# A change to a kernel

A Trainium2 kernel in raw Bass. Each change is traced through the code before it is run; then its result is given, and at the end why.

## The inputs

From the reference program:

~~~python
D_MODEL = 1024
BATCH = 1
SEQ = 256
DEPTH = 2
CTX_LEN = 256
GRID_W = 64
N_MIXERS = 2
N_HGRN = (DEPTH + 1) // 2
N_MAMBA = DEPTH // 2
EPS = 1e-6
HG_HEADS = 8
HG_KDIM = 128
HG_VDIM = D_MODEL // HG_HEADS
HG_KEY = HG_HEADS * HG_KDIM
HG_CHUNK = 16
HG_IN = 3 * HG_KEY + 2 * D_MODEL
HG_SPLITS = [HG_KEY, HG_KEY + D_MODEL, 2 * HG_KEY + D_MODEL, 3 * HG_KEY + D_MODEL]
MB_EXPAND = 2
MB_INNER = MB_EXPAND * D_MODEL
MB_HEADDIM = 64
MB_HEADS = MB_INNER // MB_HEADDIM
MB_GROUPS = 8
MB_HPG = MB_HEADS // MB_GROUPS
MB_STATE = 128
MB_GN = MB_GROUPS * MB_STATE
MB_CONV = 3
MB_CONV_CH = MB_INNER + 2 * MB_GN
MB_CHUNK = 64
MB_IN = MB_INNER + MB_CONV_CH + 2 * MB_HEADS
D_FF = 2816
kernel_name = 'hybrid_hgrn2_mamba2_prefix_dit'
_drawn_inputs = setup_inputs
def setup_inputs(seed: int = 0) -> dict:
    key = jax.random.key(seed)
    ks = jax.random.split(key, 24)
    nrm = lambda k, shape, s: jax.random.normal(k, shape, jnp.float32) * s
    D = D_MODEL
    dt0 = jnp.exp(jax.random.uniform(ks[15], (N_MAMBA, 2, MB_HEADS), jnp.float32)
                  * (math.log(0.1) - math.log(0.001)) + math.log(0.001))
    return {
        'x': nrm(ks[0], (BATCH, SEQ, D), 1.0),
        'c': nrm(ks[1], (BATCH, D), 1.0),
        'ctx': nrm(ks[2], (BATCH, CTX_LEN, D), 1.0),
        'c_ctx': nrm(ks[3], (D,), 1.0),
        'ada_w': nrm(ks[4], (DEPTH, D, 6 * D), D ** -0.5),
        'ada_b': nrm(ks[5], (DEPTH, 6 * D), 0.02),
        'pre_norm': 1.0 + nrm(ks[6], (DEPTH, 2, D), 0.05),
        'post_norm': 1.0 + nrm(ks[7], (DEPTH, 2, D), 0.05),
        'hg_w_in': nrm(ks[8], (N_HGRN, D, HG_IN), D ** -0.5),
        'hg_w_out': nrm(ks[9], (N_HGRN, D, D), D ** -0.5),
        'hg_norm': 1.0 + nrm(ks[10], (N_HGRN, D), 0.05),
        'hg_lb_logits': nrm(ks[11], (2, N_HGRN + 1, HG_KEY), 0.5),
        'mb_w_in': nrm(ks[12], (N_MAMBA, D, MB_IN), D ** -0.5),
        'mb_conv_w': nrm(ks[13], (N_MAMBA, MB_CONV, MB_CONV_CH), MB_CONV ** -0.5),
        'mb_conv_b': nrm(ks[14], (N_MAMBA, MB_CONV_CH), 0.02),
        'mb_dt_bias': dt0 + jnp.log(-jnp.expm1(-dt0)),
        'mb_a_log': jnp.log(jax.random.uniform(ks[16], (N_MAMBA, 2, MB_HEADS), jnp.float32, 1.0, 16.0)),
        'mb_d': 1.0 + nrm(ks[17], (N_MAMBA, MB_HEADS), 0.1),
        'mb_norm': 1.0 + nrm(ks[18], (N_MAMBA, MB_INNER), 0.05),
        'mb_w_out': nrm(ks[19], (N_MAMBA, MB_INNER, D), MB_INNER ** -0.5),
        'ffn_w_up': nrm(ks[20], (DEPTH, D, 2 * D_FF), D ** -0.5),
        'ffn_conv_w': nrm(ks[21], (DEPTH, 3, 3, D_FF), 1.0 / 3.0),
        'ffn_conv_b': nrm(ks[22], (DEPTH, D_FF), 0.02),
        'ffn_w_down': nrm(ks[23], (DEPTH, D_FF, D), D_FF ** -0.5),
    }
def setup_inputs(seed=0):
    import zlib
    import numpy as np
    out = dict(_drawn_inputs(seed))
    spreads = {}
    factors = {'mb_conv_b': 6.017, 'mb_d': 19.395, 'ffn_conv_b': 5.205}
    for name, (base, spread) in spreads.items():
        noise = np.random.default_rng([zlib.crc32(name.encode()), seed]).standard_normal(out[name].shape)
        drawn = base * np.exp(spread * noise) if base else spread * noise
        out[name] = jnp.asarray(drawn.astype(out[name].dtype))
    for name, factor in factors.items():
        out[name] = (out[name] * factor).astype(out[name].dtype)
    return out
~~~

## The kernel

This version passes the check below. Parts that the changes do not touch are left out, as marked.

~~~python
from contextlib import ExitStack
import concourse.bass as bass
from concourse import mybir
F32 = mybir.dt.float32
F32R = mybir.dt.float32r
U32 = mybir.dt.uint32
ALU = mybir.AluOpType
ACT = mybir.ActivationFunctionType
P = 128
D = 1024
SEQ = 256
T = 2 * SEQ
KT = D // P
EPS = 1e-6
SUB = 1024
SLOTS = 4
HEADS = 8
CH = 32
# ... lines 19 to 24 left out
FT = FF // P
FH = (12, 10)
CLAMP = 2.0 ** 62
# ... lines 28 to 33 stand in the diff
    def __call__(self, ins):
        self.n += 1
        ins.then_inc(self.sem, 1)
        return self.n
    def wait(self, n=None):
        self.eng.wait_ge(self.sem, self.n if n is None else n)
class PsumPlan:
    def __init__(self, ready, freed):
        self.ready, self.freed = ready, freed
        self.index, self.prev, self.by, self.last = {}, {}, {}, {}
        self.total, self.count = 0, {e: 0 for e in freed}
        self.filled, self.read = 0, {e: 0 for e in freed}
    def add(self, key, bank, by):
        self.prev[key] = self.last.get(bank)
        self.total += 1
        self.index[key] = (self.total, bank)
        self.count[by] += 1
        self.by[key] = (by, self.count[by])
        self.last[bank] = key
    def hold(self, key, bank, by):
        self.prev[key] = self.last.get(bank)
        self.index[key] = (None, bank)
        self.count[by] += 1
        self.by[key] = (by, self.count[by])
        self.last[bank] = key
    def loop(self, fills, reads):
        before = (self.total, dict(self.count))
        self.total += fills
        for by, n in reads.items():
            self.count[by] += n
# ... lines 64 to 68 left out
    def done(self, ins, key):
        self.filled += 1
        assert self.index[key][0] == self.filled, key
        ins.then_inc(self.ready, 1)
# ... lines 73 to 76 left out
    def wait_emptied(self, eng, key):
        by, n = self.by[key]
        eng.wait_ge(self.freed[by], n)
    def bank(self, key):
        return self.index[key][1]
    def wait_free(self, pe, key):
        if self.prev[key] is not None:
            by, n = self.by[self.prev[key]]
            pe.wait_ge(self.freed[by], n)
    def wait_ready(self, eng, key):
        eng.wait_ge(self.ready, self.index[key][0])
    def wait_empty(self, eng):
        for by, n in self.count.items():
            if n:
                eng.wait_ge(self.freed[by], n)
def rows(*groups):
    at, out = 0, {}
# ... lines 94 to 100 left out
def program(nc, a, out):
# ... lines 102 to 109 left out
    xT = sb(ctx, "xT", [P, KT, T])
    yT = sb(ctx, "yT", [P, KT, T])
# ... lines 112 to 114 left out
    whp = sb(ctx, "wh", [P, PAD + SLOTS * SUB], F32R)
# ... lines 116 to 119 left out
    gsc = sb(ctx, "gsc", [P, 2, 2, KT, 2])
# ... lines 121 to 124 left out
    sq = sb(ctx, "sq", [P, 2, T])
# ... lines 126 to 134 left out
    bank = [ctx.enter_context(nc.psum_tensor(f"bank{i}", [P, 512], F32)) for i in range(8)]
# ... lines 136 to 212 left out
    plan = PsumPlan(psum_ready, {"act": sem("psum_freed_by_act"), "dve": sem("psum_freed_by_dve")})
# ... lines 214 to 217 left out
    LATE = ada_start[HEADS]
# ... lines 219 to 245 left out
        G, S = h < HEADS, 0 <= p < HEADS
# ... lines 247 to 322 left out
        G, S, Q = g < GROUPS, 0 <= p < GROUPS, q >= 0
# ... lines 324 to 386 left out
    subs, done_at, lo_of, at = [], [], [], {}
    lo_count = {"dve": 0, "pool": 0}
    def sub(key, n, c, src, done, by="dve"):
        at[key] = len(subs)
# ... lines 391 to 435 left out
    w_landed = [sem(f"w_landed{i}") for i in range(SLOTS)]
    w_hi = sem("w_hi")
    w_lo = {"dve": sem("w_lo_dve"), "pool": sem("w_lo_pool")}
    def wait_sub(eng, n):
        by, count = lo_of[n]
        eng.wait_ge(w_lo[by], count)
# ... lines 442 to 480 left out
    act_step, dve_step, pool_step = sem("act_step"), sem("dve_step"), sem("pool_step")
# ... lines 482 to 497 left out
        r, n, done = PROWS[name], src.shape[0], 0
# ... lines 499 to 504 left out
    def ada_half(n, half):
# ... lines 506 to 510 left out
        if n == LATE + 6:
            rows = rows_out[:, :, :].rearrange("p a (b c) -> p (a b) c", b=2)
# ... lines 513 to 519 left out
    def slot(w, n, lo=0, hi=SUB):
        down = (WH_DOWN if w is whp else WL_DOWN) if n >= SHIFTED else 0
        c = PAD + n % SLOTS * SUB - down
        return w[:, c + lo:c + hi]
# ... lines 524 to 528 left out
    def _(sp):
        def load_params():
            for slot, r, k, src in pdma:
                sp.dma_start(prow[r:r + k, slot, :], src).then_inc(p_landed, 16)
# ... lines 533 to 536 left out
        def load(n):
            size, c, src = subs[n]
            if n >= SLOTS:
                wait_sub(sp, n - SLOTS)
            sp.dma_start(wraw[:, n % SLOTS, 0:size].rearrange("p (k c) -> p k c", c=c), src).then_inc(w_landed[n % SLOTS], 16)
        def load_ada(n):
            l, c = ada_order[n] // 12, 512 * (ada_order[n] % 12)
            user = n - 2 if n <= ADA_FIRST or n in (LATE + 5, LATE + 7) else n - 1
            for half in range(2):
# ... lines 546 to 554 left out
                elif user >= 0:
                    if half == 0:
                        sp.wait_ge(a_used, user + 1)
                    else:
                        plan.wait_ready(sp, ("am", user))
                raw, landed, _ = ada_half(n, half)
                sp.dma_start(raw, a["ada_w"][l][half * 512:half * 512 + 512, c:c + 512].rearrange("(k p) c -> p k c", p=P))\
                    .then_inc(landed, 16)
        for slot, r, k, src in pdma0:
            sp.dma_start(prow[r:r + k, slot, :], src).then_inc(p_landed0, 16)
# ... lines 565 to 586 left out
        after = {at["up", 0, 0, 0, 0] + 12: (LATE + 5,), at["down", 0, 1, 0, 0] + 7: (LATE + 6,), at["z", 0, 0]: (LATE + 7,),
                 at["z", 2, 0]: (LATE + 8,), at["m", 3, 1]: (LATE + 9, LATE + 10), at["m", 4, 1]: (LATE + 11,)}
# ... lines 589 to 599 left out
    def _(pool):
# ... lines 601 to 621 left out
        def part(n, i=0):
            size = subs[n][0]
            pool.wait_ge(w_hi, i * 4 + (n + 1))
            pool.tensor_tensor(slot(wlp, n, 0, size), wraw[:, n % SLOTS, 0:size], slot(whp, n, 0, size).bitcast(F32),
                               ALU.subtract).then_inc(w_lo["pool"], 1)
        def split_rest(l, w):
            for half in range(2):
                nf, t0 = FH[half], l * FT + half * FH[0]
                u0, d0 = at["up", l, half, 0, 0], at["down", l, half, 0, 0]
# ... lines 631 to 659 left out
        def y_low(n, ks):
            for k in ks:
                pool.wait_ge(hh_ready, (2 * n + 1) * KT + n * KT + k + 1)
                pool.tensor_tensor(hl[:, k, :], yT[:, k, :], hh[:, k, :].bitcast(F32), ALU.subtract).then_inc(yl_ready, 1)
        def add_square(n, m, w):
            if 1 <= m < KT - 1:
# ... lines 666 to 668 left out
                pool.tensor_tensor(sq[:, m % 2, 0:w], sq[:, m % 2, 0:w], sq[:, 1 - m % 2, 0:w], ALU.add).then_inc(sq_added, 1)
# ... lines 670 to 707 left out
    def _(act):
        step = Steps(act, act_step)
        sqx, sqy = [0], [0]
        def split_hi(n, i=0, per=0, piece=None):
            size = subs[n][0]
            act.wait_ge(w_landed[n % SLOTS], i * 16 + 16 * (n // SLOTS + 1))
            if piece is not None:
                act.wait_ge(first_piece, piece)
            elif n >= SLOTS:
                act.wait_ge(psum_ready, i * per + done_at[n - SLOTS])
            act.activation(slot(whp, n, 0, size), wraw[:, n % SLOTS, 0:size], ACT.Copy).then_inc(w_hi, 1)
        def square(m, src, n, y=False):
# ... lines 720 to 722 left out
            act.activation(sq[:, m % 2, 0:n], src, ACT.Square).then_inc(sq_ready, 1)
# ... lines 724 to 726 left out
        def rsqrt(key, n, dim, keep=None, square=None, hold=None):
# ... lines 728 to 771 left out
        def ada_rows(n):
            key = ("am", n)
            plan.wait_ready(act, key)
            if n >= 2:
                plan.wait_ready(act, ("at", n - 2))
            plan.empty(act.activation(asum[:, n % 2, :], bank[plan.bank(key)][:, :], ACT.Copy), "act", key)
# ... lines 778 to 795 left out
        for k in range(KT):
# ... lines 797 to 802 left out
            act.activation(sq4[k % 4], xT[:, k, :], ACT.Square).then_inc(first_sq, 1)
# ... lines 804 to 814 left out
        def head_square(r):
# ... lines 816 to 818 left out
            act.activation(sq[:, 0, :], bank[7][:, :], ACT.Square).then_inc(osq_ready, 1)
# ... lines 820 to 877 left out
        def y_high(ks, key):
            for k in ks:
                plan.wait_emptied(act, (key, k))
                act.activation(hh[:, k, :], yT[:, k, :], ACT.Copy).then_inc(hh_ready, 1)
# ... lines 882 to 936 left out
        def ffn_act(l, n, next_subs):
            silu_table()
            for half in range(2):
                nf = FH[half]
                u0, d0 = at["up", l, half, 0, 0], at["down", l, half, 0, 0]
# ... lines 942 to 961 left out
                def hi_copy(n, i):
                    act.wait_ge(w_hi, i * 4 + (n + 1))
                    for j in range(2):
                        act.activation(bank[6 + j][:, :], slot(whp, n, 512 * j, 512 * j + 512).bitcast(F32), ACT.Copy)\
# ... lines 966 to 972 left out
                tile(0, 0, first=True)
# ... lines 974 to 986 left out
                if half == 0:
                    r0, reads = ffp[l, half, "down"]
                    def down_tile(i, c, j0=0):
                        act.wait_ge(psum_ready, i * 2 + (r0 + c + 1))
                        act.activation(yT[:, bass.ds(i * 2 + c, 1), 0:n], bank[4 + c % 2][:, 0:n].unsqueeze(1), ACT.Copy)\
                            .then_inc(plan.freed["act"], 1)
                        for j in range(j0, 2):
                            split_hi(d0 + 2 * c + 4 + j, i, 2)
                    split_hi(d0 + 4, piece=2 * l + 1)
# ... lines 996 to 1003 left out
                else:
                    exp_ln_tables()
                    for m in range(KT):
                        if m < KT - 2:
                            for j in range(2):
                                split_hi(d0 + 2 * m + 4 + j, piece=2 * l + 2 if (m, j) == (0, 0) else None)
                        plan.wait_emptied(act, ("fy", l, m))
                        square(m, yT[:, m, 0:n], n, y=True)
                        if l == 1:
                            if m >= 2:
                                act.wait_ge(gy_used, m - 1)
                            act.activation(conv[:, m % 2, 0:n], yT[:, m, 0:n], ACT.Copy, scale=gsc[:, 1, 1, m, 0:1])\
# ... lines 1016 to 1020 left out
                                plan.empty(act.activation(rows_out[:, t, h * 512:h * 512 + 512], bank[6][:, :], ACT.Copy), "act", key)
                        if m == KT - 2 and next_subs:
# ... lines 1023 to 1041 stand in the diff
            act.activation(dst, bank[plan.bank(key)][:, 0:n], ACT.Identity, scale=prm("mb_cw", 32 + tile),
                           bias=prm("mb_cb", tile)).then_inc(centre_ready, 1)
        def decays(p, i):
# ... lines 1045 to 1063 left out
        for g in range(MB_GROUPS + 2):
# ... lines 1065 to 1067 left out
            if g == 0:
                split_hi(at["c", 0])
# ... lines 1070 to 1090 left out
            if G:
                if S:
                    plan.wait_ready(act, ("tx", p, 0))
                centre(g, 0, ("xs", g, 0), xf[:, 0, :], T, 2 * g)
                split_hi(at["z", g, 0])
            if g == 1:
                ada_rows(LATE + 7)
            if Q:
                act.wait_ge(yg_ready, q + 1)
                act.activation(sq[:, 0, :], yg[:, :], ACT.Square).then_inc(ygsq_ready, 1)
# ... lines 1101 to 1114 left out
            if G:
                centre(g, 2, ("b", g), bf[:, g % 2, :], T, 16 + g)
                split_hi(at["z", g, 0] + 2)
            if g == MB_GROUPS:
                ada_rows(LATE + 8)
# ... lines 1120 to 1128 left out
            if G:
                centre(g, 3, ("c", g), cf[:, g % 2, :], SEQ, 24 + g)
                split_hi(at["z", g, 0] + 3)
            if g == MB_GROUPS + 1:
                ada_rows(LATE + 9)
            if Q:
                key = ("yt", q)
                plan.wait_ready(act, key)
                yk = yT[:, :, :].rearrange("p a b -> p (a b)")
# ... lines 1138 to 1142 left out
            if G:
                silu_table()
                for key, dst in ((("xs", g, 0), xf[:, 0, :]), (("xs", g, 1), xf[:, 1, :]), (("b", g), bf[:, g % 2, :]),
                                 (("c", g), cf[:, g % 2, :])):
                    plan.wait_emptied(act, key)
                    act.activation(dst, dst, ACT.Silu).then_inc(conv_silu, 1)
# ... lines 1149 to 1152 left out
                for j in range(2):
                    split_hi(at["z", g, 0] + 4 + j)
        y_high((KT - 1,), "yt")
        for m in range(KT):
            key = ("y", 1, m)
            plan.wait_ready(act, key)
            plan.empty(act.activation(yT[:, m, 0:SEQ], bank[plan.bank(key)][:, 0:SEQ], ACT.Copy), "act", key)
            plan.wait_emptied(act, key)
            square(m, yT[:, m, 0:SEQ], SEQ, y=True)
            if m < KT - 1:
                for j in range(2):
# ... lines 1164 to 1175 stand in the diff
        plan.empty(act.activation(rstd[:, 0:2], bank[7][:, 0:2], ACT.Ln, scale=1.0 / D, bias=eps[:, 0:1]), "act", key)
        plan.wait_emptied(act, key)
        act.activation(rstd[:, 0:2], rstd[:, 0:2], ACT.Exp, scale=-0.5).then_inc(rstd_ready, 1)
    @block.vector
    def _(dve):
        step = Steps(dve, dve_step)
        V = dve
        def split_lo(n, i=0, lo=0, hi=None):
            size = subs[n][0]
            hi = size if hi is None else hi
            if lo == 0:
                dve.wait_ge(w_hi, i * 4 + (n + 1))
            s = n % SLOTS
            ins = dve.tensor_tensor(slot(wlp, n, lo, hi), wraw[:, s, lo:hi], slot(whp, n, lo, hi).bitcast(F32), ALU.subtract)
            if hi == size:
                ins.then_inc(w_lo["dve"], 1)
        def ada_add(n):
# ... lines 1193 to 1200 left out
            dst = mod[:, :, :, :].rearrange("p l j b -> p (l j) b")[:, j:j + 4, :]
            step(V.tensor_tensor(dst, ared[:, :, :], prm("ada_b", j, 4).unsqueeze(2).to_broadcast([P, 4, 2]), ALU.add))
        def ada_slot(h, slot):
            if 1 <= slot <= ada_of[h]:
                ada_add(ada_start[h] + slot - 1)
        def norm_scales(l, s, ks=slice(0, KT)):
            w = prm("pre", (2 * l + s) * KT, KT)[:, ks].unsqueeze(2).to_broadcast([P, ks.stop - ks.start, 2])
            sc = mod[:, l, (3 * s + 1) * KT + ks.start:(3 * s + 1) * KT + ks.stop, :]
            step(V.tensor_scalar(nsc[:, l, s, ks, :], sc, 1.0, None, ALU.add))
            step.wait()
            step(V.tensor_tensor(nsc[:, l, s, ks, :], nsc[:, l, s, ks, :], w, ALU.mult))
        def gate_scales(l, s):
            w = prm("post", (2 * l + s) * KT, KT).unsqueeze(2).to_broadcast([P, KT, 2])
            step(V.tensor_tensor(gsc[:, l, s, :, :], mod[:, l, (3 * s + 2) * KT:(3 * s + 3) * KT, :], w, ALU.mult))
            step.wait()
            step(V.tensor_tensor(gsq[:, l, s, :, :], gsc[:, l, s, :, :], gsc[:, l, s, :, :], ALU.mult))
        def products(i, l, s, m, n):
# ... lines 1218 to 1220 left out
            for b in range(n // SEQ):
                r = slice(b * SEQ, (b + 1) * SEQ)
                ins = V.scalar_tensor_tensor(out=B[m % 2][:, r], in0=yT[:, m, r], scalar=gsc[:, l, s, m, b:b + 1],
                                             in1=xT[:, m, r], op0=ALU.mult, op1=ALU.mult)
# ... lines 1225 to 1228 left out
            A, S = a_sums[i], sq[:, m % 2, :]
# ... lines 1230 to 1241 left out
            if 1 <= m < KT - 1:
                step.wait(product)
                V.tensor_tensor(B[m % 2][:, 0:n], B[m % 2][:, 0:n], B[1 - m % 2][:, 0:n], ALU.add).then_inc(b_added, 1)
                dve.wait_ge(a_added, KT * i + m + 1)
# ... lines 1246 to 1252 stand in the diff
            plan.wait_ready(dve, ("sb", l, s))
            plan.empty(V.tensor_tensor(u, bank[plan.bank(("sb", l, s))][:, 0:n], rstd[:, 0:n], ALU.mult), "dve", ("sb", l, s))
            plan.wait_emptied(dve, ("sb", l, s))
            step(V.scalar_tensor_tensor(out=ssx[:, 0:n], in0=u, scalar=2.0, in1=ssx[:, 0:n], op0=ALU.mult, op1=ALU.add))
            step.wait()
            plan.wait_ready(dve, ("sa", l, s))
            norms[0] += 1
            dve.wait_ge(rsq_ready, norms[0])
            plan.empty(V.tensor_tensor(w, bank[plan.bank(("sa", l, s))][:, 0:n], rsq[:, 0:n], ALU.mult), "dve", ("sa", l, s))
            plan.wait_emptied(dve, ("sa", l, s))
# ... lines 1263 to 1280 stand in the diff
                    step.wait(turned[m])
                else:
# ... lines 1283 to 1293 stand in the diff
                if m >= 2:
                    dve.wait_ge(hl_ready, KT * (i + 1) + m - 1)
                dve.wait_ge(x_new, xn[0])
                if (l, s, m) == (0, 1, 0):
                    plan.wait_ready(dve, ("am", LATE + 6))
                ins = V.tensor_tensor(tmp[:, m % 2, 0:n], xT[:, m, 0:n], bank[plan.bank(second)][:, 0:n], ALU.mult)
                if m < KT - 1:
# ... lines 1301 to 1309 stand in the diff
            if ms[0] == 0:
                rn[0] += 1
# ... lines 1312 to 1314 left out
            for m in range(ms[0], ms[-1] + 2):
                if m <= ms[-1]:
# ... lines 1317 to 1319 left out
                    step(V.tensor_tensor(t[:, 0:n], xT[:, m, 0:n], rstd[:, 0:n], ALU.mult))
# ... lines 1321 to 1350 left out
        for k in range(KT):
            if k % 2 == 0:
                plan.wait_ready(dve, ("xt", k))
                plan.empty(V.tensor_copy(xT[:, k, :], bank[plan.bank(("xt", k))][:, :]), "dve", ("xt", k))
# ... lines 1355 to 1358 left out
        for j in range(3):
            split_lo(j)
# ... lines 1361 to 1415 left out
        def y_low(k):
            dve.wait_ge(hh_ready, KT + k + 1)
            V.tensor_tensor(hl[:, k, :], yT[:, k, :], hh[:, k, :].bitcast(F32), ALU.subtract).then_inc(yl_ready, 1)
# ... lines 1419 to 1433 left out
        def gate_products(h, d):
# ... lines 1435 to 1459 left out
            mid, last = (CH // 2 - 1, CH - 1) if d == 0 else (CH // 2, 0)
# ... lines 1461 to 1471 left out
            first = 0 if d == 0 else 1
# ... lines 1473 to 1501 left out
            V.tensor_tensor(qx1[d][:, :, :], near(C[:, :], 1 - first), w1(1 - first), ALU.mult)
            V.tensor_tensor(parts(kx2[d]), far(A[:, :], first), w2(first), ALU.mult)
            V.tensor_tensor(parts(qx2[d]), far(C[:, :], 1 - first), w2(1 - first), ALU.mult)
            V.tensor_tensor(ch(B), ch(A), s[:, 2, :].unsqueeze(2).to_broadcast([P, NCH, CH]), ALU.mult).then_inc(qk_ready, 1)
            V.tensor_tensor(ch(Dd), ch(C), s[:, 1, :].unsqueeze(2).to_broadcast([P, NCH, CH]), ALU.mult).then_inc(qin_ready, 1)
        for h in range(HEADS):
            p = h - 1
            S = p >= 0
            if h:
                split_lo(5 * h + 3)
# ... lines 1512 to 1520 left out
            split_lo(5 * h + 4)
# ... lines 1522 to 1530 left out
            split_lo(5 * h + 5)
            if h == HEADS - 1:
                split_lo(5 * h + 6)
# ... lines 1534 to 1536 left out
        split_lo(at["y", 0, 3])
# ... lines 1538 to 1548 left out
        split_lo(at["y", 0, 4])
# ... lines 1550 to 1553 left out
        u0 = at["up", 0, 0, 0, 0]
        for m, pieces in enumerate(((at["y", 0, 5],), (at["y", 0, 6],), (at["y", 0, 7],), (), (u0,), (u0 + 1,), (u0 + 2,), ())):
            plan.wait_emptied(dve, ("y", 0, m))
            products(0, 0, 0, m, T)
            for w in pieces:
# ... lines 1559 to 1566 stand in the diff
                for dc in (-1, 0, 1):
                    if dr or dc:
                        ro = slice(max(0, -dr), 4 - max(0, dr))
# ... lines 1570 to 1579 left out
        def ffn_dve(l, n, next_subs):
            tp = taps(l, n)
            for half in range(2):
                nf = FH[half]
                u0, d0 = at["up", l, half, 0, 0], at["down", l, half, 0, 0]
                r0, reads = ffp[l, half, "up"]
# ... lines 1586 to 1589 left out
                def tile(i, c, first=False):
                    u = c % 2
                    up = 2 * c if half == 0 and c in (2, 3) else 2 * u
                    if first and half == 0 and l == 0:
                        split_lo(u0 + 4)
                    dve.wait_ge(conv_start, i * 2 + (t0 + c + 1))
                    for t, (row, o, src) in enumerate(tp):
                        if t:
                            dve.wait_ge(tap_done, i * (2 * per) + (c0 + c * per + t))
                        ins = V.scalar_tensor_tensor(out=o(conv[:, u, :]), in0=src(bank[up]),
# ... lines 1600 to 1602 left out
                        if t == 2 and not first:
                            product(i, c - 1)
                        if t >= 4 and c < nf - 2 and by_vector(l, half, c + 2, 0):
                            quarter(u0 + 2 * c + 4, i, c, t - 4)
                def quarter(n, i, c, j):
                    lo, copied = 256 * j, 2 * (c // 2 + 1) + (2 * ((FH[0] - 6) // 2) if half else -4)
                    dve.wait_ge(hi_copied, i * 2 + copied)
                    ins = dve.tensor_tensor(slot(wlp, n, lo, lo + 256), wraw[:, n % SLOTS, lo:lo + 256],
# ... lines 1611 to 1613 left out
                def product(i, c):
# ... lines 1615 to 1618 left out
                    up = 2 * c + 1 if half == 0 and c in (2, 3) else 2 * (c % 2) + 1
                    V.tensor_tensor(prod[:, c % 2, 0:n], bank[up][:, 0:n], gated[:, c % 2, 0:n], ALU.mult)\
                        .then_inc(psum_freed_dve, 1)
                tile(0, 0, first=True)
# ... lines 1623 to 1632 left out
                if half == 0:
                    with dve.Fori(0, KT // 2 - 1) as i:
                        for j in range(4):
                            split_lo(d0 + 4 + j, i)
# ... lines 1637 to 1639 left out
                    else:
# ... lines 1641 to 1643 left out
                        split_lo(d0 + 2 * KT)
                else:
                    for m in range(KT):
                        if m < KT - 2:
                            for j in range(2):
                                split_lo(d0 + 2 * m + 4 + j)
# ... lines 1650 to 1653 left out
                        plan.empty(V.tensor_tensor(yT[:, m, 0:n], bank[plan.bank(key)][:, 0:n], yT[:, m, 0:n], ALU.add),
                                   "dve", key)
                        plan.wait_emptied(dve, key)
                        if l == 0:
                            products(1, 0, 1, m, n)
                            if m == 0:
                                norm_scales(1, 0)
                        if m == KT - 2 and next_subs:
                            for j in range(2):
# ... lines 1663 to 1670 stand in the diff
            plan.wait_ready(dve, key)
            dve.wait_ge(mbs_landed, 64)
            plan.empty(V.tensor_scalar(u, bank[plan.bank(key)][0:64, :], mbs[:, 0:1], None, ALU.add), "dve", key)
# ... lines 1674 to 1687 left out
        def dt_sums():
# ... lines 1689 to 1701 left out
            for r, c, last in ends:
                step(V.tensor_scalar(elf[r, c], atf[r, c], -1.0, atf[r, last:last + 1], ALU.mult, ALU.add))
# ... lines 1704 to 1750 left out
        def join(p, i):
            plan.wait_emptied(dve, ("row", p, 1, i))
            rows = lambda x: x[:, :, :, :].rearrange("p j t l -> p (j t) l")
            V.copy_predicated(rows(wd[0][i]), past[:, :].unsqueeze(1).to_broadcast([P, 4, P]), rows(wd[1][i])).then_inc(seg_ready, 1)
        def weights(p, i):
# ... lines 1756 to 1760 left out
        for g in range(MB_GROUPS + 2):
# ... lines 1762 to 1779 left out
                conv_taps(g, 0, ("xs", g, 0), xf[:, 0, :], T, 2 * g)
# ... lines 1781 to 1807 left out
                conv_taps(g, 1, ("xs", g, 1), xf[:, 1, :], T, 2 * g + 1)
# ... lines 1809 to 1832 left out
            if S:
# ... lines 1834 to 1844 left out
                for i in range(2):
                    weights(p, i)
            if g == 0:
                ada_add(LATE + 5)
            if G:
# ... lines 1850 to 1853 left out
                split_lo(at["z", g, 0] + 3)
# ... lines 1855 to 1871 left out
            if G:
                for j in range(2):
                    split_lo(at["z", g, 0] + 4 + j)
# ... lines 1875 to 1878 left out
        for m in range(KT):
            for j in range(2):
                if m < KT - 1:
                    split_lo(at["m", 2, 0] + 2 * m + j)
            plan.wait_emptied(dve, ("y", 1, m))
            products(2, 1, 0, m, SEQ)
            if m == 2:
                ada_add(LATE + 9)
                step.wait()
# ... lines 1888 to 1895 stand in the diff
        for half in range(2):
            for t in range(2):
# ... lines 1898 to 1903 left out
    def _(pe):
        def gemm(dst, w, hi, lo, nk, k0=0, need=None):
            skip = dict(skip_group_check=True) if k0 else {}
            for k in range(k0, nk):
                if need is not None:
                    need(k)
                W, L = w(whp, k), w(wlp, k)
                pe.matmul(dst, W, hi(k), start=(k == 0), stop=False, **skip)
                pe.matmul(dst, W, lo(k), start=False, stop=False, **skip)
                ins = pe.matmul(dst, L, hi(k), start=False, stop=(k == nk - 1), **skip)
            return ins
        def gemm_ks(dst, w, hi, lo, nk, ks, need):
            for k in ks:
                need(k)
                W, L = w(whp, k), w(wlp, k)
                pe.matmul(dst, W, hi(k), start=(k == 0), stop=False, skip_group_check=True)
# ... lines 1920 to 1938 stand in the diff
            wait_sub(pe, n)
        def tile_w(n, c=P):
            return lambda w, k: slot(w, n + k * c // SUB, k * c % SUB, k * c % SUB + c)
        def project(key, n=T, k0=0):
            need_sub(at[key])
# ... lines 1944 to 1962 left out
        def ada_block(n):
            key = ("am", n)
            plan.wait_free(pe, key)
            for half in range(2):
                _, landed, count = ada_half(n, half)
                pe.wait_ge(landed, count)
# ... lines 1969 to 1974 left out
        def ada_turn(n):
            key = ("at", n)
            plan.wait_emptied(pe, ("am", n))
# ... lines 1978 to 1981 left out
        def ada_slot(h, slot):
            if 1 <= slot <= ada_of[h]:
                ada_turn(ada_start[h] + slot - 1)
            if slot < ada_of[h]:
                ada_block(ada_start[h] + slot)
# ... lines 1987 to 1989 left out
        key = ("ss", "pre", 0, 0)
# ... lines 1991 to 2065 left out
        for key in (("v", 0), ("g", 0), ("q", 0)):
            plan.wait_free(pe, key)
        dst = lambda key: bank[plan.bank(key)][:, :]
        products = [(dst(("v", 0)), tile_w(0), KT, lambda ins: plan.done(ins, ("v", 0))),
# ... lines 2070 to 2082 left out
        def early(n, products, ks, hi, lo, tile):
# ... lines 2084 to 2151 left out
        def x_rows(t, half):
# ... lines 2153 to 2155 left out
            for c in range(4):
                ins = pe.transpose(bank[6][:, c * P:(c + 1) * P], xT[:, 4 * half + c, t * P:(t + 1) * P], ident[:, :])
# ... lines 2158 to 2167 left out
        def token_sums():
# ... lines 2169 to 2171 left out
            for j, (done, n) in enumerate(((sq_added, (KT - 2) * (sqm[0] // KT)), (sq_ready, sqm[0]))):
                pe.wait_ge(done, n)
                for t in range(2):
                    ins = pe.matmul(bank[7][:, t:t + 1], sq[:, (KT + j) % 2, t * P:(t + 1) * P], ones[:, 0:1],
                                    start=(j == 0 and t == 0), stop=(j == 1 and t == 1), skip_group_check=True)
            plan.done(ins, key)
        def both_sums(i, l, s, n):
            sqm[0] += KT
            even, odd = KT % 2, 1 - KT % 2
            for key, tiles, added, most, ready in ((("ss", l, s), [sq[:, j, :] for j in range(2)], sq_added, (KT - 2) * (i + 1), sq_ready),
                                                   (("sb", l, s), b_sums[i], b_added, KT * i + KT - 1, b_added)):
                plan.wait_free(pe, key)
                dst = bank[plan.bank(key)][:, 0:n]
                pe.wait_ge(added, most)
                pe.matmul(dst, ones[:, :], tiles[even][:, 0:n], start=True, stop=False)
                pe.wait_ge(ready, KT * (i + 1))
                plan.done(pe.matmul(dst, ones[:, :], tiles[odd][:, 0:n], start=False, stop=True), key)
# ... lines 2189 to 2199 left out
                ada_turn(LATE + 2)
        need_sub(at["y", 0, KT - 1])
# ... lines 2202 to 2207 stand in the diff
            fhi, flo = (lambda k: fh[:, k, 0:n]), (lambda k: fl[:, k, 0:n])
            for half in range(2):
                nf = FH[half]
                u0, d0 = at["up", l, half, 0, 0], at["down", l, half, 0, 0]
                r0, reads = ffp[l, half, "up"]
                v0 = reads["dve"]
# ... lines 2214 to 2227 stand in the diff
                        for part in range(2):
                            need_sub(u0 + 2 * c + part)
# ... lines 2230 to 2233 left out
                            elif (c, part) == (3, 0):
                                plan.wait_emptied(pe, ("am", (LATE + 3, LATE + 11)[l]))
                            elif c == 3:
                                plan.wait_emptied(pe, ("r", l, 0))
                            elif l == 0:
                                plan.wait_emptied(pe, ("am", LATE + 4))
                            gemm(bank[2 * (c % 4) + part][:, 0:n], tile_w(u0 + 2 * c + part), hi, lo, KT)\
                                .then_inc(psum_ready, 1)
                    u0, v1, pairs = u0 + 12, v0 + 12, pairs - 3
                made = {"dve": l, "pool": 4 - l}
                with pe.Fori(0, pairs) as i:
                    for u in range(2):
                        for part in range(2):
                            by, count = lo_of[u0 + 2 * u + part]
                            pe.wait_ge(w_lo[by], i * made[by] + count)
                            pe.wait_ge(psum_freed_dve, i * 4 + (v1 + 2 * u - 3 + part))
                            gemm(bank[2 * u + part][:, 0:n], tile_w(u0 + 2 * u + part), hi, lo, KT).then_inc(psum_ready, 1)
# ... lines 2251 to 2258 left out
                for m, k0, k1 in ((0, 0, KT), (0, KT, nf - 1), (1, 0, KT), (0, nf - 1, nf), (1, KT, nf)):
                    key = ("fy", l, m)
                    def need_first(k, m=m):
                        if k in (0, KT):
                            need_sub(d0 + 2 * m + k // KT)
# ... lines 2264 to 2276 left out
                if half == 0:
                    r0, reads, d0 = r0 + 2, {"act": reads["act"] + 2}, d0 + 4
                    with pe.Fori(0, KT // 2 - 1) as i:
                        for u in range(2):
                            by, count = lo_of[d0 + 2 * u]
                            pe.wait_ge(w_lo[by], i * 4 + count)
                            pe.wait_ge(plan.freed["act"], i * 2 + (reads["act"] + u - 1))
                            def need_both(k, u=u):
                                if k == KT:
                                    by, count = lo_of[d0 + 2 * u + 1]
                                    pe.wait_ge(w_lo[by], i * 4 + count)
# ... lines 2288 to 2290 left out
                else:
                    if l == 1:
                        x_rows(0, 0)
                    for m in range(2, KT):
                        need_sub(d0 + 2 * m)
                        key = ("fy", l, m)
                        if l == 0 and m == KT - 1:
                            need_sub(d0 + 2 * m + 1)
# ... lines 2299 to 2304 stand in the diff
                            if k == KT:
                                need_sub(d0 + 2 * m + 1)
# ... lines 2307 to 2315 left out
                    if l == 1:
                        token_sums()
                        y_rows(KT - 2, [("out", t, 0) for t in range(2)])
# ... lines 2319 to 2329 stand in the diff
            plan.wait_free(pe, key)
            for i, src in enumerate((dtf, elf)):
# ... lines 2332 to 2361 left out
        def mb_early(ks):
            need_sub(at["m", 1, 1])
            early(1, [(("y", 1, m), out_w(m)) for m in range(2)], ks, *y_tiles, 2)
        for g in range(MB_GROUPS + 2):
            p, q = g - 1, g - 2
            G, S, Q = g < MB_GROUPS, 0 <= p < MB_GROUPS, q >= 0
            if G and g:
                project(("xs", g, 0))
# ... lines 2370 to 2381 left out
            if g == 1:
                ada_block(LATE + 7)
                key = ("xs", g, 1)
                need_sub(at[key])
# ... lines 2386 to 2447 left out
            if G:
                key = ("z", g)
                need_sub(at["z", g, 1])
                plan.wait_free(pe, key)
                w = tile_w(at["z", g, 0], 256)
                for t in range(2):
                    dst, r = bank[plan.bank(key)][:, t * 256:(t + 1) * 256], slice(t * P, (t + 1) * P)
                    for k in range(KT):
                        pe.matmul(dst, hh[:, k, r], w(whp, k), start=(k == 0), stop=False)
                        pe.matmul(dst, hl[:, k, r], w(whp, k), start=False, stop=False)
                        ins = pe.matmul(dst, hh[:, k, r], w(wlp, k), start=False, stop=(k == KT - 1))
# ... lines 2459 to 2461 left out
            if S:
                key = ("dg", p)
                plan.wait_free(pe, key)
                for j in range(4):
                    if j % 2 == 0:
                        pe.wait_ge(w_ready, 2 * p + j // 2 + 1)
                    for t in range(2):
                        ins = pe.matmul(bank[7][:, t * 256 + j * HD:t * 256 + (j + 1) * HD], wd[0][j // 2][:, j % 2, t, :],
# ... lines 2470 to 2475 stand in the diff
            key = ("y", 1, m)
            if m == KT - 1:
# ... lines 2478 to 2482 left out
                ada_turn(LATE + 9)
                ada_block(LATE + 10)
# ... lines 2485 to 2490 stand in the diff
          "hg_lb_logits", "mb_w_in", "mb_conv_w", "mb_conv_b", "mb_dt_bias", "mb_a_log", "mb_d", "mb_norm", "mb_w_out",
          "ffn_w_up", "ffn_conv_w", "ffn_conv_b", "ffn_w_down"]
# ... lines 2493 to 2507 left out
~~~

## The check

Each version is built for the chip and then run in the instruction-level simulator with its race detector on. The run must end, and the outputs must be finite and agree with the reference within bounds. A version can fail by a data race, a semaphore race, a deadlock, NaN or inf, wrong values, a read of memory that it has not written, or a refusal by the build. The simulator fills memory that was never written with NaN and refuses most reads of bytes that still belong to an earlier tile.

## Change 1, to the kernel above

~~~diff
--- before.py
+++ after.py
@@ -28,6 +28,7 @@
 FPLACE = 72
 WH_DOWN, WL_DOWN = 112, 80
 PAD = 128
+BUSY = (18, 18, 9, 16)
 class Steps:
     def __init__(self, eng, sem):
         self.eng, self.sem, self.n = eng, sem, 0
@@ -1023,19 +1024,19 @@
                             for j in range(2):
                                 split_hi(d0 + 2 * m + 4 + j)
         psum_freed_dve = plan.freed["dve"]
+        split_hi(at["up", 0, 0, 1, 1])
         rsqrt(("ss", 0, 0), T, D, square=2, hold=("r", 0, 0))
-        split_hi(at["up", 0, 0, 1, 1])
+        ada_rows(LATE + 3)
         second_rsqrt(0, T)
         shift_high(0, 0, 1)
-        ada_rows(LATE + 3)
         ada_rows(LATE + 4)
         ffn_act(0, T, True)
+        split_hi(at["b", 0] - 1)
         rsqrt(("ss", 0, 1), T, D, square=4, hold=("r", 0, 1))
-        for j in (1, 0):
-            split_hi(at["b", 0] - j)
+        split_hi(at["b", 0])
+        ada_rows(LATE + 5)
         second_rsqrt(1, T)
         shift_high(1, 1, 0)
-        ada_rows(LATE + 5)
         ada_rows(LATE + 6)
         def centre(g, i, key, dst, n, tile):
             plan.wait_ready(act, key)
@@ -1164,12 +1165,12 @@
                     split_hi(at["m", m, j] + SLOTS)
             if m == 1:
                 ada_rows(LATE + 10)
+        split_hi(at["m", KT - 1, 0] + SLOTS)
         rsqrt(("ss", 1, 0), SEQ, D, square=6, hold=("r", 1, 0))
-        for j in range(2):
-            split_hi(at["m", KT - 1, j] + SLOTS)
+        split_hi(at["m", KT - 1, 1] + SLOTS)
+        ada_rows(LATE + 11)
         second_rsqrt(2, SEQ)
         shift_high(2, 1, 1, SEQ)
-        ada_rows(LATE + 11)
         ffn_act(1, SEQ, False)
         key = ("ss", 1, 1)
         plan.wait_ready(act, key)
@@ -1246,7 +1247,8 @@
                 if m > 1:
                     dve.wait_ge(sq_added, (KT - 2) * i + m - 1)
                 V.tensor_tensor(S[:, 0:n], S[:, 0:n], sq[:, 1 - m % 2, 0:n], ALU.add).then_inc(sq_added, 1)
-        def variance(l, s, n):
+        def variance(l, s, n, early):
+            split_lo(early)
             u, w = sq[:, 0, 0:n], sq[:, 1, 0:n]
             rn[0] += 1
             dve.wait_ge(rstd_ready, rn[0])
@@ -1263,18 +1265,20 @@
             step(V.tensor_tensor(ssx[:, 0:n], ssx[:, 0:n], w, ALU.add))
             step.wait()
             V.tensor_scalar(ssx[:, 0:n], ssx[:, 0:n], 0.0, None, ALU.max).then_inc(var_ready, 1)
-        def add_and_norm(l, s, n, weights):
+        def add_and_norm(l, s, n, rows, weight=None):
             i = 2 * l + s
             first, second = ("r", l, s), ("r2", l, s)
             turned = {}
             rn[0] += 1
             def turn(m):
-                ins = V.tensor_tensor(sq[:, m % 2, 0:n], yT[:, m, 0:n], bank[plan.bank(first)][:, 0:n], ALU.mult)
+                ins = V.tensor_tensor(bank[6][:, at6(m):at6(m) + n], yT[:, m, 0:n], bank[plan.bank(first)][:, 0:n], ALU.mult)
                 if m < KT - 1:
                     turned[m] = step(ins)
                 else:
                     plan.empty(ins, "dve", first)
+            at6 = lambda m: m % 2 * SEQ if n == SEQ else 0
             dve.wait_ge(rb_ready, i + 1)
+            plan.wait_emptied(dve, ("am", rows))
             turn(0)
             for m in range(KT):
                 if m < KT - 1:
@@ -1283,11 +1287,11 @@
                     plan.wait_emptied(dve, first)
                 for b in range(n // SEQ):
                     r = slice(b * SEQ, (b + 1) * SEQ)
-                    ins = V.scalar_tensor_tensor(out=xT[:, m, r], in0=sq[:, m % 2, r], scalar=gsc[:, l, s, m, b:b + 1],
+                    ins = V.scalar_tensor_tensor(out=xT[:, m, r], in0=bank[6][:, at6(m) + r.start:at6(m) + r.stop], scalar=gsc[:, l, s, m, b:b + 1],
                                                  in1=xT[:, m, r], op0=ALU.mult, op1=ALU.add)
                 ins.then_inc(x_new, 1)
                 xn[0] += 1
-                if m < KT - 1:
+                if n == SEQ and 1 <= m < KT - 1:
                     turn(m + 1)
                 if m == 0:
                     dve.wait_ge(rstd_ready, rn[0])
@@ -1301,9 +1305,10 @@
                     ins.then_inc(hf_ready, 1)
                 else:
                     plan.empty(ins, "dve", second)
-                if m == 0:
-                    for w in weights:
-                        split_lo(w)
+                if m < KT - 1 and (m == 0 or n == T):
+                    turn(m + 1)
+                if m == 1 and weight is not None:
+                    split_lo(weight)
             hhn[0] += KT
         xn, rn, norms = [0], [0], [0]
         def modulated(l, s, n=T, ms=range(KT)):
@@ -1559,8 +1564,8 @@
                 split_lo(w)
             if m == 3:
                 ada_add(LATE + 2)
-        variance(0, 0, T)
-        add_and_norm(0, 0, T, (u0 + 3,))
+        variance(0, 0, T, u0 + 3)
+        add_and_norm(0, 0, T, LATE + 3)
         def taps(l, n):
             out = []
             for dr in (-1, 0, 1):
@@ -1663,8 +1668,8 @@
                                 split_lo(d0 + 2 * m + 4 + j)
         psum_freed_dve = plan.freed["dve"]
         ffn_dve(0, T, True)
-        variance(0, 1, T)
-        add_and_norm(0, 1, T, (at["b", 0] - 1, at["b", 0]))
+        variance(0, 1, T, at["b", 0] - 1)
+        add_and_norm(0, 1, T, LATE + 5, at["b", 0])
         u, e, w = dtw[:, 0, :], dtw[:, 1, :], dtw[:, 2, :]
         def dt_bias():
             key = ("dt",)
@@ -1888,8 +1893,8 @@
                 norm_scales(1, 1)
             if m == 4:
                 ada_add(LATE + 10)
-        variance(1, 0, SEQ)
-        add_and_norm(1, 0, SEQ, [at["up", 1, 0, 1, j] for j in range(2)])
+        variance(1, 0, SEQ, at["up", 1, 0, 1, 0])
+        add_and_norm(1, 0, SEQ, LATE + 11, at["up", 1, 0, 1, 1])
         ffn_dve(1, SEQ, False)
         dve.wait_ge(rstd_ready, rn[0] + 1)
         plan.wait_emptied(dve, ("xr", 1, 1))
@@ -1920,19 +1925,25 @@
                 pe.matmul(dst, W, lo(k), start=False, stop=False, skip_group_check=True)
                 ins = pe.matmul(dst, L, hi(k), start=False, stop=(k == nk - 1), skip_group_check=True)
             return ins
-        def by_tile(count, products, n=T, ks=range(KT)):
+        def by_tile(count, products, n=T, ks=range(KT), last=None):
             hi, lo = act_tiles(n)
             for k in ks:
                 pe.wait_ge(hl_ready, count + k + 1)
                 for dst, w, nk, finish in products:
                     if k >= nk:
                         continue
+                    if last is not None and k == 0 and dst is products[-1][0]:
+                        need_sub(last)
                     W, L = w(whp, k), w(wlp, k)
                     pe.matmul(dst, W, hi(k), start=(k == 0), stop=False, skip_group_check=True)
                     pe.matmul(dst, W, lo(k), start=False, stop=False, skip_group_check=True)
                     ins = pe.matmul(dst, L, hi(k), start=False, stop=(k == KT - 1), skip_group_check=True)
                     if k == KT - 1:
                         finish(ins)
+        def stay_busy(b, n, piece):
+            pe.wait_ge(w_hi, piece + 1)
+            for _ in range(n):
+                pe.matmul(bank[b][:, :], slot(whp, piece, 0, P), slot(whp, piece, 0, T), start=True, stop=True)
         def act_tiles(n=T):
             return (lambda k: hh[:, k, 0:n]), (lambda k: hl[:, k, 0:n])
         def need_sub(n):
@@ -2202,6 +2213,8 @@
         last_tile(0, 0, 0, T, ("y", 0, KT - 1), tile_w(at["y", 0, KT - 1]), *act_tiles(), KT)
         ada_block(LATE + 3)
         ada_block(LATE + 4)
+        plan.wait_emptied(pe, ("y", 0, 4))
+        stay_busy(0, BUSY[0], at["up", 0, 0, 0, 0])
         def ffn_pe(l, n, hl_count):
             psum_freed_dve = plan.freed["dve"]
             hi, lo = act_tiles(n)
@@ -2214,14 +2227,13 @@
                 pairs, v1 = nf // 2, v0
                 if half == 0:
                     need_sub(u0 + 2)
-                    need_sub(u0 + 3)
                     up = lambda u, part: (bank[2 * u + part][:, 0:n], tile_w(u0 + 2 * u + part), KT,
                                           lambda ins: ins.then_inc(psum_ready, 1))
                     first = [up(0, 0), up(0, 1), up(1, 0), up(1, 1)]
                     if l == 0:
-                        by_tile(hl_count - KT, first, n)
+                        by_tile(hl_count - KT, first, n, last=u0 + 3)
                     else:
-                        by_tile(hl_count - KT, first, n, range(KT - 3))
+                        by_tile(hl_count - KT, first, n, range(KT - 3), last=u0 + 3)
                         for one in first:
                             by_tile(hl_count - KT, [one], n, range(KT - 3, KT))
                     for c in range(2, 6):
@@ -2299,6 +2311,7 @@
                             last_tile(1, 0, 1, n, key, tile_w(d0 + 2 * m), fhi, flo, nf)
                             ada_block(LATE + 5)
                             ada_block(LATE + 6)
+                            stay_busy(2, BUSY[1], at["xs", 0, 0])
                             continue
                         plan.wait_free(pe, key)
                         def need_last(k, m=m):
@@ -2319,11 +2332,11 @@
                         y_rows(KT - 1, [("out", t, 1) for t in range(2)])
         ffn_pe(0, T, 2 * KT)
         first = (("xs", 0, 0), ("dt",), ("xs", 0, 1), ("b", 0))
-        need_sub(at[("b", 0)])
+        need_sub(at[("b", 0)] - 1)
         for key in first:
             plan.wait_free(pe, key)
         by_tile(2 * KT, [(bank[plan.bank(key)][0:64, :] if key == ("dt",) else dst(key), tile_w(at[key], 64 if key == ("dt",) else P), KT,
-                          lambda ins, key=key: plan.done(ins, key)) for key in first])
+                          lambda ins, key=key: plan.done(ins, key)) for key in first], last=at[("b", 0)])
         def dt_turns():
             pe.wait_ge(dt_dve, 4)
             key = ("tk", 0)
@@ -2470,6 +2483,8 @@
                                         xtok[:, t, j * HD:(j + 1) * HD], start=(j == 0 and t == 0), stop=(j == 3 and t == 1),
                                         skip_group_check=True)
                 plan.done(ins, key)
+        plan.wait_free(pe, ("y", 1, 2))
+        stay_busy(2, BUSY[2], at["m", 0, 0])
         pe.wait_ge(yl_ready, 2 * KT)
         for m in range(KT):
             need_sub(at["m", m, 1])
@@ -2485,6 +2500,8 @@
             if m == 3:
                 ada_turn(LATE + 10)
         ada_block(LATE + 11)
+        plan.wait_emptied(pe, ("at", LATE + 10))
+        stay_busy(3, BUSY[3], at["up", 1, 0, 0, 0])
         ffn_pe(1, SEQ, 4 * KT)
     ctx.close()
 INPUTS = ["x", "c", "ctx", "c_ctx", "ada_w", "ada_b", "pre_norm", "post_norm", "hg_w_in", "hg_w_out", "hg_norm",
~~~

### Trace

1. Hunks in order.
 - `BUSY` adds the counts 18, 18, 9, 16.
 - ACT: one `split_hi` moves ahead of each `rsqrt`; `ada_rows(LATE + 3)`, `+ 5` and `+ 11` move ahead of `second_rsqrt`. Touched: whp slots, `w_hi`, `asum`, the act freed count.
 - `variance` begins with `split_lo(early)`.
 - `add_and_norm`: `turn` writes bank 6 instead of `sq`, at offset `at6(m)`, after waiting for `("am", rows)`; the turns and the remaining `split_lo` move.
 - The three call sites pass the weights and rows.
 - PE: `by_tile` gains `last`, and `stay_busy` is new, writing bank 0, 2, 2 and 3 at four sites; the early `need_sub` calls are relaxed.

2. ACT, first site. Let u0 = `at["up",0,0,0,0]`. The Vector list ends the y pieces at `at["y",0,7]` and goes on with u0, so u0+3 minus SLOTS is `("y",0,7)`. `split_hi(u0+3)` waits for `psum_ready` to reach that fill. Can PE need `rsqrt` before it? No: `("ss",0,0)` itself needs `sq_ready` from the square of tile 7, which follows that same fill. The wait was already implied.

3. The second and third sites have the same shape. The two `next_subs` pieces come after `d0+15`; PE's first keys are xs0, dt, xs1, b, so `at["b",0]-1` replaces `d0+14` and `at["b",0]` replaces `d0+15`. Both are read by the last down tile, whose output ACT has squared before this point. For layer 1, `at["m",7,0]+4` is up+2 and `at["m",7,1]+4` is up+3, matching DVE's `at["up",1,0,1,0]` and `[1,1]`. Nothing is skipped or doubled, so `w_hi` still rises in piece order.

4. DVE's `split_lo(early)` waits for `w_hi` at n+1, and ACT issues that split before the `rsqrt` whose `rstd_ready` DVE needs next. wlp is overwritten only after ACT's wait on the old consumer's `psum_ready`. `w_lo["dve"]` order stays u0+2, u0+3, then `split_lo(u0 + 4)`. No cycle arises here.

5. Could `ada_rows(LATE + 3)` before `second_rsqrt` deadlock? It needs the `am` fill and `("at", LATE + 1)`. PE issues `ada_block(LATE + 3)` right after `last_tile`, and `ada_turn(LATE + 2)` comes earlier still. If the bank's previous holder is a sum, DVE empties it in `variance`, which needs `rstd_ready` from the first `rsqrt` and no second one. For `+5`, PE's block precedes `stay_busy`; for `+11`, `ada_turn(LATE + 9)` is issued inside the y loop. The body of `second_rsqrt` is left out; its inputs appear to be `ssx` through `var_ready`, and whether it empties a plan key on ACT cannot be read.

6. Is `turn` legal? `yT` is SBUF and `bank[first]` is the only PSUM tensor input; the output is fp32 PSUM. The later `scalar_tensor_tensor` has `in0` in bank 6 and `in1` in SBUF. The Trainium skill's PSUM page allows at most one PSUM tensor input on VectorE and 4-byte writes, and both hold. `at6` is bound before `turn(0)` runs.

7. Run n = 512: `at6` is always 0. `turn(0)`, then m = 0 waits, `step.wait(turned[0])`, two reads of bank 6 for b = 0, 1, `x_new` on the second. Then `dve.wait_ge(x_new, xn[0])` waits for their completion before the bottom `turn(1)` overwrites the bytes. m = 3 is the same. At m = 6 the bottom runs `turn(7)`, which empties `first`; m = 7 waits for it through `plan.wait_emptied(dve, first)`. Both the read-after-write and the reuse are ordered.

8. Run n = 256: offsets 0, 256, 0, ... `turn(1)` is at the bottom of m = 0. At m = 1 the read uses 256..511 and `turn(2)` writes 0..255, whose readers at m = 0 were awaited on `x_new`. At m = 6 `turn(7)` writes the upper half, read at m = 5 and awaited there. The bottom condition is false for 1 <= m, so no turn runs twice.

9. Who else is in bank 6? For l = 0 and 1 the up tile c = 3, part 0 writes `bank[6]` after waiting only for `("am", LATE + 3)` or `LATE + 11`, which now says nothing about DVE's turns. Does anything else order it? `by_tile` on the first four tiles runs first and reaches `hl_ready` at count+8. Its k = 7 part follows `x_new` of m = 7 through DVE's product and hh/hl. That increment sits on the last bank-6 reader, so PE comes after it. In layer 1 the first `range(KT-3, KT)` call reaches the same count before c = 2.

10. For (0,1) the next holder of bank 6 is unseen. If one of xs0, dt, xs1, b lay there, `wait_free` would cover only `am` LATE+5. The bank assignments are left out, so no fault can be drawn from this.

11. `by_tile` with `last`: the test `dst is products[-1][0]` compares objects from the same list, so it fires at k = 0 on the fourth product. The wait is met by `split_lo(u0+3)` before `variance`, or by b / up+3 at m = 1 on DVE. Does DVE reach m = 1 without PE? Its waits there are `x_new`, `turned` and, from m = 2, `hl_ready`, none of which needs PE's product. The split calls in layer 1's later `by_tile` runs start at k = 5, after the wait. Earlier pieces are covered by `need_sub(u0 + 2)` and `need_sub(at[("b", 0)] - 1)` in counting order.

12. `stay_busy` operands: whp is F32R, 128 stationary and 512 moving columns of a 1024-column piece, output one bank. `w_hi >= piece + 1` covers the reads, and these pieces are still unconsumed by PE, so no later split replaces them first; PE matmuls complete in program order. ACT splits each piece without waiting for anything PE issues after `stay_busy`: u0 follows y4, xs0 comes at m = 6, up of layer 1 follows m = 6.

13. Output banks. Bank 0 waits for `("y",0,4)`, bank 2 for the holder before `("y",1,2)`, bank 3 for `("at", LATE + 10)`, which DVE empties in `ada_add` at m = 4. The second site has no wait. Bank 2 last held an up tile of half 1 (c = 9, u = 1); the last down tile needs `fh`/`fl` of that tile, made from the conv that read bank 2, so those reads are over. Whether a sum or `am` LATE+6 lies in bank 2 is left out. Results are overwritten by a later `start=True`.

14. Forecast: no printed line gives a cycle or an unordered pair. The riskiest access is DVE's reuse of bank 6 against PE's c = 3 tile, closed by `pe.wait_ge(hl_ready, count + k + 1)` behind `x_new`. The remaining risk is the unseen bank map around the unguarded `stay_busy(2, BUSY[1], ...)`, which would show as a data race. A pass is expected.

Verdict before the run: it passes the check (chance of passing: 73 in 100).

### Result

The version passed the check. It also gave the right result on a Trainium2 chip.

## Why change 1 passed

A near version failed with a data race:

~~~text
RaceCondition: Single-core race (core 0)
WRITE(bank6) without proper synchronization with prior op READ(bank6) which is DVE instruction #625, but this WRITE is only synchronized with DVE instructions through #624.
Prior Instruction I-5023 : DVE TensorScalarPtr wait:S[dve_step]>=178 out=[dt.float32@xT_set+512:[[4096, 128], [1, 256]]] in=[dt.float32@bank6_set:[[512, 128], [1, 256]], dt.float32@gsc_set+2:[[64, 128], [1, 1]], dt.float32@xT_set+512:[[4096, 128], [1, 256]]] op0=AluOpType.mult reverse0=False op1=AluOpType.add reverse1=False apply_transpose=False is_tensor_scalar_addr=False is_scalar_tensor_tensor=True is_tensor_tensor_scan=False negate_second_output=False 
[cut]
~~~

From that version to this one:

~~~diff
--- before.py
+++ after.py
@@ -1272,9 +1272,10 @@
             rn[0] += 1
             def turn(m):
-                ins = V.tensor_tensor(bank[6][:, 0:n], yT[:, m, 0:n], bank[plan.bank(first)][:, 0:n], ALU.mult)
+                ins = V.tensor_tensor(bank[6][:, at6(m):at6(m) + n], yT[:, m, 0:n], bank[plan.bank(first)][:, 0:n], ALU.mult)
                 if m < KT - 1:
                     turned[m] = step(ins)
                 else:
                     plan.empty(ins, "dve", first)
+            at6 = lambda m: m % 2 * SEQ if n == SEQ else 0
             dve.wait_ge(rb_ready, i + 1)
             plan.wait_emptied(dve, ("am", rows))
@@ -1287,9 +1288,9 @@
                 for b in range(n // SEQ):
                     r = slice(b * SEQ, (b + 1) * SEQ)
-                    ins = V.scalar_tensor_tensor(out=xT[:, m, r], in0=bank[6][:, r], scalar=gsc[:, l, s, m, b:b + 1],
+                    ins = V.scalar_tensor_tensor(out=xT[:, m, r], in0=bank[6][:, at6(m) + r.start:at6(m) + r.stop], scalar=gsc[:, l, s, m, b:b + 1],
                                                  in1=xT[:, m, r], op0=ALU.mult, op1=ALU.add)
                 ins.then_inc(x_new, 1)
                 xn[0] += 1
-                if 1 <= m < KT - 1:
+                if n == SEQ and 1 <= m < KT - 1:
                     turn(m + 1)
                 if m == 0:
@@ -1305,6 +1306,6 @@
                 else:
                     plan.empty(ins, "dve", second)
-                if m == 0:
-                    turn(1)
+                if m < KT - 1 and (m == 0 or n == T):
+                    turn(m + 1)
                 if m == 1 and weight is not None:
                     split_lo(weight)
~~~

The most fragile place is the single bank 6 that now holds each `turn(m)` product, read by `scalar_tensor_tensor` and then overwritten by the next turn, all on DVE. In the near version `if 1 <= m < KT - 1:` ran `turn(m + 1)` straight after `ins.then_inc(x_new, 1)`, with no wait between, into the same columns `bank[6][:, 0:n]`.

The message names the reader. `xT_set+512` is m = 1, `gsc_set+2` is l = 0, s = 0, b = 0, so n = 512 and the read covers columns 0 to 255. The unnamed write is likely `turn(2)`. It was ordered only through DVE #624, while the read is #625.

Here, for n == T, the turn stands below `dve.wait_ge(x_new, xn[0])`, whose increment is on the second read. For n == SEQ the early turn stays, but `at6` alternates 0 and 256. `turn(m + 1)` then overwrites the half read at m - 1, and that reader was awaited at m - 1.

The deciding rule comes from the message: DVE program order alone does not release bytes still being read. The Trainium skill measures only stale read-after-write on one engine, not this order. The near version on a chip: not run.

The trace in hindsight. Steps 7 and 8 decided it: they ran both widths and found the `x_new` wait, or the other half, between each reader and the next writer. Step 11 says the weight split comes "before `variance`"; `split_lo(early)` is its first line. Step 11 also lists DVE's waits as "x_new, turned and, from m=2, hl_ready"; reaching m = 1 also needs `dve.wait_ge(rstd_ready, rn[0])` and, at (0, 1, 0), `("am", LATE + 6)`, which PE fills before that `by_tile`, so its conclusion stands. Step 12 calls the pieces "still unconsumed by PE" and does not trace the third one, `at["m", 0, 0]`, which `mb_early` is written to use ahead of the y loop; it is safe for another reason, since ACT's `split_hi(at["m", m, j] + SLOTS)` replaces it only after its wait on `("y", 1, 0)`, a tile that PE finishes in the loop after `stay_busy`. Steps 5, 10 and 13 rested on left-out lines: the body of `second_rsqrt` and the bank map. The pass settles those doubts for this run.

To carry over. When a temporary that one engine both writes and reads moves into one shared PSUM bank, check for each width that the next write either follows a wait that covers the previous reader, or an explicit drain, or lands in bytes whose reader was already awaited; that engine's program order alone is not enough.
